# A change to a kernel

A Trainium2 kernel in raw Bass. Each change is traced through the code before it is run; then its result is given, and at the end why.

## The inputs

From the reference program:

~~~python
D_MODEL = 1024
BATCH = 1
SEQ = 512
DEPTH = 1
N_GROUPS = 4
GROUP_WIDTH = D_MODEL // N_GROUPS
HEAD_DIM = 64
GROUP_HEADS = GROUP_WIDTH // HEAD_DIM
CONV_CH = GROUP_WIDTH
CONV_WIDTH = 3
NSA_HEADS = GROUP_HEADS
CMP_LEN = 32
CMP_STRIDE = 16
SLC_LEN = 64
N_SLC = 16
WINDOW = 512
CMP_HIDDEN = GROUP_WIDTH
MLA_HEADS = GROUP_HEADS
Q_LORA = 3 * GROUP_WIDTH // 4
KV_LORA = GROUP_WIDTH // 2
NOPE_DIM = HEAD_DIM
ROPE_DIM = HEAD_DIM // 2
V_DIM = HEAD_DIM
ROPE_THETA = 10000.0
SB_HEADS = GROUP_HEADS
N_BUCKETS = 32
MAX_DISTANCE = 128
D_FF = 4 * D_MODEL
Q_BLOCK = 128
EPS = 1e-6
A_SIZES = [CONV_CH] * 3
NSA_SIZES = [NSA_HEADS * HEAD_DIM] + [HEAD_DIM] * 6 + [3 * NSA_HEADS]
MLA_SIZES = [Q_LORA, KV_LORA, ROPE_DIM]
SB_SIZES = [SB_HEADS * HEAD_DIM] * 3
IN_SIZES = A_SIZES + NSA_SIZES + MLA_SIZES + SB_SIZES
IN_COLS = sum(IN_SIZES)
f32 = jnp.float32
DEPTH_2 = 2
N_MIXERS = 2
CONV_WIDTH_2 = 31
HGRN_HEADS = 8
HGRN_DK = D_MODEL // HGRN_HEADS
CHUNK = 64
def setup_inputs(seed=0):
    out = dict(first_inputs(seed))
    for name, value in second_inputs(seed + 1).items():
        if name != "x":
            out[name + "_2"] = value
    return out
def setup_inputs(seed=0):
    import zlib
    import numpy as np
    out = dict(_drawn_inputs(seed))
    spreads = {}
    factors = {'conv_b': 6.911,
     'nsa_q_norm': 8.0,
     'nsa_k_norm': 8.0,
     'mla_q_a_norm': 7.399,
     'mla_kv_norm': 5.377,
     'mla_q_norm': 8.0,
     'mla_k_norm': 7.435,
     'out_norm_w': 3.776,
     'norm2_w': 3.689,
     'norm1_g_2': 6.578,
     'norm2_g_2': 9.257,
     'ada_b_2': 4.506,
     'conv_dw_b_2': 64.0,
     'conv_ln_g_2': 64.0,
     'conv_ln_b_2': 200.0,
     'hgrn_lb_logits_2': 8.0,
     'hgrn_gn_g_2': 26.929}
    for name, (base, spread) in spreads.items():
        noise = np.random.default_rng([zlib.crc32(name.encode()), seed]).standard_normal(out[name].shape)
        drawn = base * np.exp(spread * noise) if base else spread * noise
        out[name] = __import__('jax').numpy.asarray(drawn.astype(out[name].dtype))
    for name, factor in factors.items():
        out[name] = (out[name] * factor).astype(out[name].dtype)
    return out
~~~

## The kernel

This version passes the check below. Parts that the changes do not touch are left out, as marked.

~~~python
import math
from contextlib import ExitStack
import numpy as np
import concourse.bass as bass
from concourse import mybir
F32 = mybir.dt.float32
F32R = mybir.dt.float32r
I32 = mybir.dt.int32
BF16 = mybir.dt.bfloat16
ALU = mybir.AluOpType
ACT = mybir.ActivationFunctionType
AXX = mybir.AxisListType.X
S = 512
D = 1024
KC = 8
# ... lines 16 to 21 left out
NSPLIT = 2
# ... lines 23 to 34 left out
COFF = {}
# ... lines 36 to 39 left out
NCON = _o
# ... lines 41 to 69 left out
def interleave(*tasks):
    live = [[list(steps), n, 0] for steps, n in tasks]
    out = []
    while live:
        x = min(live, key=lambda v: (v[2] + 1) / v[1])
        x[2] += 1
        if x[0]:
            out += x[0].pop(0)
        else:
            live.remove(x)
    return out
def wide(v, *dims):
    return bass.AP(v.tensor, v.offset, [list(v.ap[0])] + [list(d) for d in dims])
class Engine:
# ... lines 84 to 86 left out
    def wait_ge(self, sem, value):
        if value > self.met.get(id(sem), 0):
            self.e.wait_ge(sem, value)
            self.met[id(sem)] = value
# ... lines 91 to 96 left out
    def load_table(self, func):
        want = TABLES.get(func)
        if want and self.table != want:
            self.table = want
            self.e.preload_act_table_set(want)
    def act(self, out, in_, func, **kw):
        self.load_table(func)
        return self.e.activation(out, in_, func, **kw)
class Names:
    pass
class Banks:
# ... lines 108 to 112 left out
        self.mm = 0
    def claim(self, key, b, readers=1, told=True):
        assert key not in self.of
        before = self.emptied[b]
        self.used[b] += told
        self.emptied[b] += readers
        self.of[key] = (b, self.used[b], self.emptied[b])
        return b, before
# ... lines 121 to 125 left out
    def full(self, key):
        b, n, _ = self.of[key]
        return self.full_[b], n
    def evac(self, key):
        b, _, n = self.of[key]
        return self.evac_[b], n
# ... lines 132 to 137 left out
def chunk(c, parts=4):
    return [[("w", c, q, parts)] for q in range(parts)]
def jobs(lo, hi):
    out = []
    for k in range(lo, hi + 3):
        turn = []
# ... lines 144 to 159 left out
    for at, step in more:
        turns[at].append(step)
    return turns
def mix_steps():
# ... lines 164 to 171 left out
    two = chunk(6) + chunk(7) + chunk(8) + chunk(9)
    two = behind(two, *((h + 2, ("rev", h)) for h in range(4)), *((h + 3, ("reve", h)) for h in range(4)), (8, ("t8add",)))
# ... lines 174 to 191 left out
    early, late = four + passes[:-9], passes[-9:]
# ... lines 193 to 196 left out
class Job:
    def __init__(self, k):
        self.k = k
        self.s, self.p, self.u = k % 2, k % 3, k % 4
        self.kind = "mla" if k < 16 else "sb" if k < 32 else "nsa"
# ... lines 202 to 204 left out
        self.h = r % 4
        self.n = 128 * (self.i + 1)
# ... lines 207 to 241 stand in the diff
NU = {"mix": 0, "ffn": 1, "conv": 2, "m0": 3, "hgrn": 4, "m1": 5, "final": 6}
HH = {n: 8 * i for i, n in enumerate(("mix", "wout", "ffn", "conv", "cout", "m0", "hgrn", "hout", "m1"))}
HL = {"mix": 0, "wout": 8, "ffn": 10, "conv": 18, "cout": 26, "m0": 34, "hgrn": 42, "hout": 50, "m1": 58}
HH_OUT = {c: n for n, c in enumerate(OUT_ORDER)}
FIRST = {"ffn": ("ffn1", 0), "conv": ("cin", 0), "m0": ("m01", 0), "hgrn": ("hin", 0), "m1": ("m11", 0)}
# ... lines 247 to 250 left out
def allocate(nc, ctx, a):
    P = Program()
    P.nc, P.a = nc, a
    def sb(name, shape, dt=F32, where=ctx):
        return where.enter_context(nc.sbuf_tensor(name, shape, dt))
    def sem(name):
        return ctx.enter_context(nc.semaphore(name))
    P.PS = [ctx.enter_context(nc.psum_tensor(f"ps{i}", [128, 512], F32)) for i in range(8)]
    P.own = {n: sem("own_" + n) for n in ("pe", "act", "dve", "sp")}
# ... lines 260 to 266 stand in the diff
    Z.out = sem("stored")
    Z.whi, Z.wlo, Z.ada, Z.mod, Z.cw1, Z.cond = (sem(n) for n in (
        "w_hi", "w_lo", "ada_col", "mod", "cw1_used", "cond"))
    Z.sq, Z.acc, Z.rs, Z.xn, Z.hh, Z.hl = (sem(n) for n in ("sq", "acc", "rs", "xn", "hh", "hl"))
    Z.sqr, Z.fh, Z.fl = (sem(n) for n in ("hid", "hid_hi", "hid_lo"))
    (Z.kr, Z.sqm, Z.bsum, Z.inv, Z.lat, Z.rot, Z.qr, Z.rq, Z.sb, Z.kk, Z.t8, Z.zeros, Z.bl, Z.pa, Z.pd, Z.lg, Z.hs,
     Z.kc, Z.cl, Z.ce, Z.cp, Z.yasq, Z.yan, Z.gr, Z.yn, Z.gate) = (sem("m_" + n) for n in (
        "kr", "sqm", "bsum", "inv", "lat", "rot", "qr", "rq", "sb", "kk", "t8", "zeros", "bl", "pa", "pd", "lg", "hs",
        "kc", "cl", "ce", "cp", "yasq", "yan", "gr", "yn", "gate"))
# ... lines 276 to 283 stand in the diff
    P.hl = sb("hl", [128, KC, S], F32R)
    P.raw = [sb(f"raw{i}", [128, KC, QC]) for i in range(NRAW)]
    P.WH = [sb(f"wh{i}", [128, KC, QC], F32R) for i in range(NSPLIT)]
    P.WL = [sb(f"wl{i}", [128, KC, QC], F32R) for i in range(NSPLIT)]
    P.vec = sb("vec", [128, NVEC])
    P.con = sb("con", [128, 384])
    P.epst = sb("epst", [128, 1])
    P.mod = sb("mod", [128, 96])
    P.ag = sb("ag", [128, 32])
    P.R = sb("R", [128, S])
    P.ident, P.ones, P.bd = P.con[:, 0:128], P.con[:, 128:256], P.con[:, 256:384]
    P.sq = [sb(f"nrm_sq{i}", [128, S]) for i in range(2)]
    P.acc = sb("nrm_acc", [128, S])
    M = P.M = Names()
    with ExitStack() as ph:
        M.y = sb("my", [128, 4, 768], where=ph)
        M.vtok = sb("mvt", [128, 4, 384], where=ph)
        M.vml = sb("mvm", [128, 4, 256], where=ph)
        M.L = [sb(f"mL{i}", [128, S], where=ph) for i in range(2)]
        M.P = [sb(f"mP{i}", [128, S], where=ph) for i in range(2)] + [P.acc]
        M.PT = [sb(f"mPT{i}", [128, S], where=ph) for i in range(2)]
        M.st1 = sb("mst", [128, 16], where=ph)
        M.tA, M.tB = P.sq
        M.sqT = [sb(f"msq{i}", [128, S], where=ph) for i in range(2)]
        M.skT = [sb(f"msk{i}", [128, S], where=ph) for i in range(2)]
        M.T8 = sb("mT8", [128, 4, S], where=ph)
        M.qn = [sb(f"mqn{i}", [128, S], where=ph) for i in range(2)]
        M.ks = sb("mks", [128, S], where=ph)
        M.kw = sb("mkw", [128, S], where=ph)
        M.kc2 = [sb(f"mkc{i}", [128, S], where=ph) for i in range(2)]
        M.G = sb("mG", [128, 4, 12], where=ph)
        M.rel = sb("mrel", [32, 4], where=ph)
        M.cw2 = sb("mcw2", [128, 2, 2, 64], where=ph)
        M.vcz = sb("mvcz", [128, 4, 64], where=ph)
        M.hd = sb("mhd", [128, 2, 2, 32], where=ph)
        M.kcT = sb("mkcT", [128, 32], where=ph)
        M.sc = sb("msc", [128, 4, 16], where=ph)
        M.ms = sb("mms", [128, 128], where=ph)
        M.mc = sb("mmc", [128, S], where=ph)
        M.qh = sb("mqh", [128, 4, S], where=ph)
        M.kh = sb("mkh", [128, 4, S], where=ph)
        M.rq = sb("mrq", [128, 2, 16], where=ph)
        M.g96 = sb("mg96", [128, 1], where=ph)
        X = P.xT
        M.cs = X[:, 0:2, :].rearrange("p a b -> p (a b)")
        M.cos, M.sin = M.cs[:, 0:S], M.cs[:, S:2 * S]
        M.wq = X[:, 2:4, :]
        M.wkv = X[:, 4, :]
        M.cq = [X[:, 5, :], X[:, 6, :]]
        M.kv = X[:, 7, :]
        Xf = X[:, 0:3, :].rearrange("p a b -> p (a b)")
        M.C = [Xf[:, 0:S + 1], Xf[:, S + 1:2 * S + 2]]
        M.SQ = [M.tA, M.P[0], M.P[1], M.L[1]]
        M.kraw = M.L[0]
        M.rot = M.PT
        M.stage = M.sqT[0]
        M.junk = M.tB[:, 0:256]
        M.yf = M.y[:, :, :].rearrange("p a b -> p (a b)")
        M.oh = [M.yf[0:32, 512:1024], M.yf[0:32, 1536:1664]]
        M.rev = M.yf[:, 2304:2432]
        M.t8 = M.T8[0:4, 0:2, :].rearrange("p a b -> p (a b)")
        qf = M.qh[:, :, :].rearrange("p a b -> p (a b)")
        kf = M.kh[:, :, :].rearrange("p a b -> p (a b)")
        M.bl = [qf[:, 496 * x:496 * x + 496].rearrange("p (a b) -> p a b", a=16) for x in range(2)]
        M.PcT = qf[:, 992:1504]
        M.Lc, M.Ok, M.Pc = (kf[:, 512 * x:512 * x + 512].rearrange("p (a b) -> p a b", a=16) for x in range(3))
        M.hid = kf[0:31, 512:768]
        M.va, M.vb = kf[:, 1536:2048], qf[:, 1504:2018]
        M.ya = M.kc2
    P.scr = nc.dram_tensor("scr", [4, 640], F32).ap()
    P.F = {}
# ... lines 355 to 375 left out
    H = P.H = Names()
    with ExitStack() as ph:
        H.y = sb("hy", [128, 8, S], where=ph)
        H.msk = sb("hmsk", [128, 7, 128], I32, ph)
        H.W = [sb(f"hW{i}", [128, 4, S], where=ph) for i in range(2)]
        H.WB = sb("hWB", [128, 2, S], where=ph)
# ... lines 382 to 391 stand in the diff
        H.omlb = sb("homlb", [128, 8], where=ph)
    P.slabs = slab_list()
    P.index = {s: n for n, s in enumerate(P.slabs)}
    P.split_order = [n for n, s in enumerate(P.slabs) if s[0] in SPLIT_KINDS]
    P.split_pos = {n: p for p, n in enumerate(P.split_order)}
    P.spent = {}
    P.early = {name: P.split_pos[P.index[slab]] + 1 for name, slab in FIRST.items()}
    P.cw1_spent = {}
    return P
def V(P, name, i=0, n=1, p=128):
# ... lines 402 to 409 left out
def pieces(P, p, part=None):
# ... lines 411 to 414 left out
def diag(x):
# ... lines 416 to 432 left out
def pe_project(pe, P, key, slab, m, need, xh=None, xl=None, M=128, order=range(KC), bank=None, parts=1):
    Z, PS = P.Z, P.PS
    p = P.split_pos[P.index[slab]]
    xh = xh or (lambda k: P.hh[:, k, :])
    xl = xl or (lambda k: P.hl[:, k, :])
    b, before = P.banks.claim_mm(key) if bank is None else P.banks.claim(key, bank)
    wh, wl = P.WH[p % NSPLIT], P.WL[p % NSPLIT]
    c = slice(128 * m, 128 * m + M)
    out = PS[b][0:M, :]
    pe.wait_ge(Z.evac[b], before)
    pe.wait_ge(Z.wlo, p + 1)
    n = len(order)
    for i, k in enumerate(order):
        for w in need(k):
            pe.wait_ge(*w)
        pe.e.matmul(out, wh[:, k, c], xh(k), start=i == 0, stop=False)
        pe.e.matmul(out, wh[:, k, c], xl(k), start=False, stop=False)
        t = pe.e.matmul(out, wl[:, k, c], xh(k), start=False, stop=i == n - 1)
        if i == n - 1:
            t.then_inc(Z.full[b], 1)
            P.spent[p] = P.banks.full(key)
        elif (i + 1) % (n // parts) == 0:
            yield
    yield
def pe_whole(*args, **kw):
    for _ in pe_project(*args, **kw):
        pass
def pe_pair(a, b):
    for _ in zip(a, b):
        pass
def pe_row_sum(pe, P, name):
    Z, n = P.Z, NU[name] + 1
    b, before = P.banks.claim_mm(("row", name))
# ... lines 466 to 470 left out
    if name in FIRST:
        b, before = P.banks.claim(("idle", name), 7, readers=0, told=False)
        pe.wait_ge(Z.evac[b], before)
        for _ in range(6):
            pe.e.matmul(P.PS[b][:, 0:384], P.ones, P.con[:, :], start=True, stop=True)
def normed(P, name):
    return lambda k: [(P.Z.hl, HL[name] + k + 1)]
def pe_out(pe, P, name, need, begun=()):
# ... lines 479 to 487 left out
    Z, F, f = P.Z, P.F[name], 32 * ("ffn", "m0", "m1").index(name)
# ... lines 489 to 498 left out
def pe_mix(pe, P):
    Z, M, PS, banks = P.Z, P.M, P.PS, P.banks
    mm, tr = pe.e.matmul, pe.e.transpose
    ident, ones = P.ident, P.ones
    live = {}
    def take(key, b, readers=1, told=True):
        _, before = banks.claim(key, b, readers=readers, told=told)
        pe.wait_ge(Z.evac[b], before)
        return PS[b], b
    def take_mm(key):
        b, before = banks.claim_mm(key)
# ... lines 510 to 514 left out
    for step in MIX_STEPS:
        kind = step[0]
        if kind == "w":
            c, q, parts = step[1:]
# ... lines 519 to 522 left out
        elif kind == "lsum":
            o, _ = take("cq", 6, told=False)
# ... lines 525 to 528 left out
            o, _ = take("kv", 7, told=False)
# ... lines 530 to 552 left out
        elif kind == "nsum":
            u = "n" + str(step[1])
            o, _ = take(u, 5 + step[1], told=False)
            x = squares(u)
            mm(o[:, :], P.bd, x[:, :], start=True, stop=True).then_inc(Z.bsum, 1)
        elif kind == "ksum":
            u = "k" + str(step[1])
            o, _ = take(u, 2 + step[1], told=False)
# ... lines 561 to 571 left out
        elif kind == "tok":
# ... lines 573 to 575 left out
            pe.wait_ge(*banks.evac(("w", c)))
            for j in range(4):
# ... lines 578 to 584 stand in the diff
                mm(o[0:4, 0:n], M.rel[:, :], M.oh[x], start=True, stop=True).then_inc(Z.full[b], 1)
        elif kind == "rev":
            o, b = take(step, 7)
            pe.wait_ge(Z.sc2, 16)
            mm(o[:, :], M.rev, M.T8[:, step[1], :], start=True, stop=True).then_inc(Z.full[b], 1)
# ... lines 590 to 613 left out
        elif kind == "av":
            J = JOBS[step[1]]
            o, _ = take(step, 6)
# ... lines 617 to 646 left out
        elif kind == "cmpt":
            x = step[1]
            o, _ = take(step, 7)
# ... lines 650 to 665 left out
        elif kind == "kcs":
            o, _ = take("kcsum", 7, told=False)
# ... lines 668 to 724 left out
def pe_conv(pe, P):
    Z, C, PS, banks = P.Z, P.C, P.PS, P.banks
    mm = pe.e.matmul
# ... lines 728 to 731 left out
    for j in range(KC):
# ... lines 733 to 735 left out
        b, before = banks.claim(("tap", j), 4 + i)
# ... lines 737 to 744 left out
    _, before = banks.claim("mean", 2)
    pe.wait_ge(Z.evac[2], before)
# ... lines 747 to 749 left out
    mm(PS[2][:, :], P.ones, C.y[:, 7, :], start=False, stop=True).then_inc(Z.full[2], 1)
    _, before = banks.claim("var", 3, told=False)
    pe.wait_ge(Z.evac[3], before)
    for j in range(KC):
        pe.wait_ge(Z.var_sq, j + 1)
        mm(PS[3][:, :], P.ones, C.sg[j % 2][:, :], start=j == 0, stop=j == 7).then_inc(Z.var, 1)
# ... lines 756 to 762 stand in the diff
        nonlocal lvl
        lvl += 1
        return 2 + (lvl - 1) % 2
    for step in HGRN_STEPS:
# ... lines 767 to 783 stand in the diff
            pe.wait_ge(Z.evac[b], before)
            pe.wait_ge(Z.ds, h + 1)
            for j in range(4):
                s = slice(j * 128, (j + 1) * 128)
                t = mm(PS[b][:, s], H.kk[:, s], H.qs[h % 2][:, s], start=True, stop=True)
            t.then_inc(Z.full[b], 1)
        elif kind == "lv":
            h, l = step[1:]
            w = level_arrays(H, h, l)
            b, before = banks.claim(step, level_bank())
            pe.wait_ge(Z.evac[b], before)
# ... lines 795 to 801 left out
        elif kind == "x128":
            h, w = step[1], level_arrays(H, step[1], 7)
            b, before = banks.claim(step, level_bank())
# ... lines 805 to 810 left out
        elif kind == "x256":
            h, w = step[1], level_arrays(H, step[1], 8)
            for d in range(2):
                b, before = banks.claim(("x256", h, d), 6 - d)
                q0 = 256 * (1 - d)
                pe.wait_ge(Z.evac[b], before)
                pe.wait_ge(Z.up, 8 * h + 8)
                pe.wait_ge(Z.sw, 8 * h + 8)
                for x in range(2):
                    j = 2 * d + x
                    t = mm(PS[b][:, x * 256:(x + 1) * 256], w[:, K1, j * 128:(j + 1) * 128], w[:, Q1, q0:q0 + 256],
                           start=True, stop=True)
                t.then_inc(Z.full[b], 1)
        elif kind == "pv":
            h = step[1]
            _, before = banks.claim(step, 5)
            pe.wait_ge(Z.evac[5], before)
# ... lines 828 to 842 stand in the diff
                _, before = banks.claim(("ns", h // 4), 7, told=False)
                pe.wait_ge(Z.evac[7], before)
            pe.wait_ge(Z.os, h + 1)
            mm(PS[7][32 * g:32 * g + 32, :], P.ones[:, 0:32], H.tmp[:, :], start=True, stop=True).then_inc(Z.ns, 1)
        elif kind == "sc":
            h, g = step[1], step[1] % 4
            _, before = banks.claim(step, 6)
            pe.wait_ge(Z.evac[6], before)
# ... lines 851 to 853 left out
        elif kind == "hout":
            begun = [pe_project(pe, P, ("hout", c), ("hout", c // 2), c % 2, normed(P, "hout"), parts=8, bank=b)
# ... lines 856 to 875 left out
def act_split(act, P, p, part=None):
    if p >= len(P.split_order):
        return
    Z, n = P.Z, P.split_order[p]
# ... lines 880 to 884 left out
def act_slab(act, P, slab, part=None):
    p = P.split_pos[P.index[slab]] + 1
    if p not in P.early.values():
        act_split(act, P, p, part)
def act_copy(act, P, key, dst, part=slice(0, 128), cols=slice(0, 512)):
# ... lines 890 to 892 left out
def act_rsqrt(act, P, b, p, n, cols=slice(0, 512)):
# ... lines 894 to 898 left out
    Z, n = P.Z, NU[name]
# ... lines 900 to 914 left out
def act_rsqrt_of(act, P, key, p, n, cols=slice(0, 512)):
    P.ln_evac = P.banks.evac(key)[1]
    act_rsqrt(act, P, P.banks.bank(key), p, n, cols)
def act_norm(act, P, name, shift=None):
    Z = P.Z
# ... lines 920 to 937 left out
    Z, F, f = P.Z, P.F[name], 32 * ("ffn", "m0", "m1").index(name)
# ... lines 939 to 967 left out
        act.did(act.act(o, o, ACT.Ln, scale=1.0 / n, bias=P.epst[0:p, :]))
# ... lines 969 to 972 left out
def act_mix(act, P):
    Z, M, PS, banks = P.Z, P.M, P.PS, P.banks
# ... lines 975 to 980 left out
    for step in MIX_STEPS:
        kind = step[0]
        if kind == "w":
            c, q, parts = step[1:]
# ... lines 985 to 1201 left out
def act_conv(act, P):
    Z, C, PS, banks = P.Z, P.C, P.PS, P.banks
    def gate(j):
# ... lines 1205 to 1231 left out
def act_swap(act, P, h, l):
    Z, H, B = P.Z, P.H, 2 ** l
    if l:
        act.wait_ge(Z.up, 8 * h + l)
        act.wait_ge(*P.banks.full(("lv", h, l - 1)))
    else:
        act.wait_ge(Z.w, 2 * h + 2)
        if h:
            act.wait_ge(*P.banks.full(("x128", h - 1)))
    dst, src = level_arrays(H, h, l + 1)[:, 0:2, :], H.W[h % 2][:, K2:Q2 + 1, :]
    run = [[S, 2], [4 * B, 128 // B], [1, 2 * B]]
    act.act(wide(dst[:, 0, B:B + 1], *run), wide(src[:, 0, B:B + 1], *run), ACT.Copy).then_inc(Z.sw, 1)
def act_hgrn(act, P):
    Z, H, PS, banks = P.Z, P.H, P.PS, P.banks
    act.wait_ge(Z.lbd, 1)
    act.act(H.lb[:, :], H.lb[:, :], ACT.Sigmoid).then_inc(Z.lb, 1)
    for step in HGRN_STEPS:
# ... lines 1249 to 1257 stand in the diff
            b = banks.bank(key)
            act.wait_ge(*banks.full(key))
            if w == 0:
                if h >= 2:
                    act.wait_ge(*banks.full(("x256", h - 2, 1)))
                act.act(H.qs[i][:, :], PS[b][:, :], ACT.Sigmoid).then_inc(Z.qsig, 1)
            elif w in (1, 2):
                act.act(H.F[i][:, w - 1, :], PS[b][:, :], ACT.Sigmoid).then_inc(Z.f, 1)
# ... lines 1266 to 1285 stand in the diff
            if h:
                act.wait_ge(*banks.full(("pv", h - 1)))
            b = banks.bank(step)
            act.act(diag(H.AT), PS[b][:, :].rearrange("p (j t) -> p j t", j=4), ACT.Copy).then_inc(Z.evac[b], 1)
        elif kind == "lv":
            act_swap(act, P, *step[1:])
        elif kind == "x128":
# ... lines 1293 to 1295 left out
            act.act(wide(H.AT[:, 0, 128:129], [2 * S + 256, 2], [S - 128, 2], [1, 128]),
                    PS[b][:, :].rearrange("p (a x t) -> p a x t", a=2, x=2), ACT.Copy).then_inc(Z.evac[b], 1)
        elif kind == "x256":
            for d in range(2):
# ... lines 1300 to 1302 left out
                act.act(H.AT[:, 2 * d:2 * d + 2, q0:q0 + 256], PS[b][:, :].rearrange("p (x t) -> p x t", x=2),
                        ACT.Copy).then_inc(Z.evac[b], 1)
        elif kind == "pv":
            h = step[1]
            act.wait_ge(*banks.full(step))
            if h:
# ... lines 1309 to 1317 stand in the diff
            if n == 3:
                act.wait_ge(*banks.full(("sc", 3)))
# ... lines 1320 to 1326 stand in the diff
                act.wait_ge(Z.y7, 1)
            else:
                act.wait_ge(*banks.evac(("sc", h)))
            act.act(P.hh[:, h, :], H.y[:, h, :], ACT.Copy).then_inc(Z.hh, 1)
    act.load_table(ACT.Ln)
# ... lines 1332 to 1339 left out
    Z = P.Z
# ... lines 1341 to 1362 left out
def dve_split(dve, P, p, part=None):
    if p >= len(P.split_order):
        return
    Z, n = P.Z, P.split_order[p]
# ... lines 1367 to 1372 left out
def dve_slab(dve, P, slab, part=None):
    p = P.split_pos[P.index[slab]] + 1
    if p not in P.early.values():
        dve_split(dve, P, p, part)
def dve_sum_squares(dve, P, name, c):
    Z, n = P.Z, NU[name]
# ... lines 1379 to 1382 left out
def dve_norm(dve, P, name, gain, shift=None):
    Z, n = P.Z, NU[name]
# ... lines 1385 to 1412 left out
def dve_out(dve, P, name, after, gate=None):
# ... lines 1414 to 1418 left out
def dve_ffn(dve, P, name, after, gate=None):
    Z, F, f = P.Z, P.F[name], 32 * ("ffn", "m0", "m1").index(name)
# ... lines 1421 to 1459 left out
        for w, (gname, sc) in enumerate((("g1", 8), ("g2", 32))):
# ... lines 1461 to 1465 left out
def dve_mix(dve, P):
    Z, M, PS, banks = P.Z, P.M, P.PS, P.banks
# ... lines 1468 to 1472 left out
    for step in MIX_STEPS:
        kind = step[0]
        if kind == "w":
            c, q, parts = step[1:]
# ... lines 1477 to 1531 left out
        elif kind == "qk":
# ... lines 1533 to 1539 left out
            if J.soft:
# ... lines 1541 to 1554 left out
                if J.kind == "mla":
                    dve.wait_ge(*banks.evac(step))
# ... lines 1557 to 1563 stand in the diff
            n = J.n
            C, p = M.C[J.s], M.P[J.p][:, 0:n]
# ... lines 1566 to 1704 left out
def dve_conv(dve, P):
    Z, C, PS, banks = P.Z, P.C, P.PS, P.banks
# ... lines 1707 to 1709 left out
    def gate(j):
# ... lines 1711 to 1754 left out
    for j in range(KC + 1):
        if j < KC:
            tt(C.y[:, j, :], C.y[:, j, :], P.R[:, :], ALU.mult).then_inc(Z.yr, 1)
        if j:
            dve.wait_ge(Z.hh, HH["cout"] + j)
            tt(P.hl[:, j - 1, :], C.pr[(j - 1) % 2][:, :], P.hh[:, j - 1, :].bitcast(F32),
               ALU.subtract).then_inc(Z.hl, 1)
    dve_out(dve, P, "cout", "m0", lambda c: mcol(P, 0, 2, c))
def dve_hgrn(dve, P):
    Z, H, PS, banks = P.Z, P.H, P.PS, P.banks
    tt, ts, stt = dve.e.tensor_tensor, dve.e.tensor_scalar, dve.e.scalar_tensor_tensor
    dve.e.tensor_tensor(H.lb[:, :], V(P, "lb", 8, 8), V(P, "lb", 0, 8), ALU.subtract).then_inc(Z.lbd, 1)
    dve.wait_ge(Z.lb, 1)
    dve.did(ts(H.omlb[:, :], H.lb[:, :], -1.0, 1.0, ALU.mult, ALU.add))
    def step_up(h, l):
        B, n = 2 ** l, S >> l
        w, now, new = H.W[h % 2], level_arrays(H, h, l), level_arrays(H, h, l + 1)
        off = S - (S >> (l - 1)) if l else 0
        f = H.T[:, :, off:off + n] if l else H.F[h % 2][:, :, :]
# ... lines 1774 to 1781 stand in the diff
        if l < 7:
            dve.wait_ge(Z.sw, 8 * h + l + 1)
            tt(inner(w[:, K2, :], B), inner(now[:, K1, :], B), totals(f, n, 0, 1, 3, 0, B), ALU.mult)
            t = tt(inner(w[:, Q2, :], B), inner(now[:, Q1, :], B), totals(f, n, 0, 0, 3, 1, B), ALU.mult)
        t.then_inc(Z.up, 1)
        if l < 7:
            tv = f.rearrange("p d (n two) -> p d n two", two=2)
            to = off + n if l else 0
            dve.did(tt(H.T[:, :, to:to + n // 2], tv[:, :, :, 0], tv[:, :, :, 1], ALU.mult))
    def place(h, l):
        b = banks.bank(("lv", h, l))
        dve.wait_ge(*banks.full(("lv", h, l)))
        dve.wait_ge(*banks.evac(("diag", h)))
        dve.wait_ge(Z.mask, 16)
        if l:
            dve.wait_ge(*banks.evac(("lv", h, l - 1)))
        dve.e.copy_predicated(diag(H.AT), wide(H.msk[:, l, :], [0, 4], [1, 128]),
                              PS[b][:, :].rearrange("p (j t) -> p j t", j=4)).then_inc(Z.evac[b], 1)
    for step in HGRN_STEPS:
# ... lines 1801 to 1809 stand in the diff
            b = banks.bank(key)
            if w == 0:
                dve.wait_ge(Z.qsig, h + 1)
                tt(H.qs[i][:, :], H.qs[i][:, :], PS[b][:, :], ALU.mult).then_inc(Z.evac[b], 1)
            elif w in (1, 2):
# ... lines 1815 to 1824 left out
                   ALU.mult).then_inc(Z.w, 1)
                if w == 2:
# ... lines 1827 to 1833 stand in the diff
            h, l = step[1:]
            step_up(h, l)
            if l:
                place(h, l - 1)
# ... lines 1838 to 1847 stand in the diff
            else:
                dve.wait_ge(Z.rs, RS["y7"])
                stt(y, PS[5][:, :], V(P, "gn", h), P.R[:, :], ALU.mult, ALU.mult).then_inc(Z.evac[5], 1)
                dve.wait_ge(*banks.evac(("pv", 7)))
                tt(y, y, H.sg[i][:, :], ALU.mult).then_inc(Z.y7, 1)
        elif kind == "sc":
# ... lines 1854 to 1856 left out
            dve.wait_ge(*banks.evac(("pv", h)))
# ... lines 1858 to 1867 left out
    Z = P.Z
# ... lines 1869 to 1889 left out
def sync_program(e, P):
    sp = Engine(e, P.own["sp"])
    Z, M, C, H, a, banks = P.Z, P.M, P.C, P.H, P.a, P.banks
    dma = sp.e.dma_start
# ... lines 1894 to 1903 left out
        kind, i = P.slabs[n]
        dma(P.raw[n % NRAW][:, :, :], a[kind][i]).then_inc(Z.ring[n % NRAW], 16)
    def shifts(j):
# ... lines 1907 to 1910 left out
        for g in range(4):
            for s in range(4):
                dma(C.u4[i][32 * s:32 * s + 32, g, :],
                    C.u[i][32 * g:32 * g + 32, s:s + S + 4 * NG - 4]).then_inc(Z.u4[i], 16)
    def con(name, n):
        return a["con"][:, COFF[name]:COFF[name] + n]
    dma(P.con[:, :], a["con"][:, 0:384]).then_inc(Z.con, 16)
    dma(P.vec[:, :], a["vec"]).then_inc(Z.con, 16)
    for c in range(KC):
# ... lines 1920 to 1928 stand in the diff
    dma(M.mc[:, 384:512], con("mc", 128)).then_inc(Z.mla, 16)
    sp.wait_ge(Z.xn, 8)
    dma(M.cs, con("cos", 2 * S)).then_inc(Z.mla, 16)
    dma(M.wq, a["wq"]).then_inc(Z.mla, 16)
    dma(M.wkv, a["wkv"]).then_inc(Z.mla, 16)
    for n in range(NRAW, len(P.slabs)):
        if P.slabs[n - NRAW] == ("win", 10):
            sp.wait_ge(Z.pd, 16)
            for c in range(KC):
                dma(P.xT[:, c, :], a["xT"][c]).then_inc(Z.x, 16)
# ... lines 1939 to 1963 left out
def build(nc, a):
    with ExitStack() as ctx:
        P = allocate(nc, ctx, a)
        block = ctx.enter_context(nc.Block())
        @block.tensor
        def _(e):
            tensor_program(e, P)
        @block.scalar
        def _(e):
            scalar_program(e, P)
        @block.vector
        def _(e):
            vector_program(e, P)
        @block.sync
        def _(e):
            sync_program(e, P)
def _cols(w, c):
    r = w.shape[0] // 1024
    return np.ascontiguousarray(
        w.reshape(r, 8, 128, c, 256).transpose(0, 3, 2, 1, 4).reshape(r * c, 128, 8, 256))
# ... lines 1984 to 1988 left out
def constants():
    con = np.zeros((128, NCON), np.float32)
# ... lines 1991 to 1998 left out
    con[:, COFF["cos"]:COFF["cos"] + 512] = np.tile(np.cos(ang), (8, 1))
    con[:, COFF["sin"]:COFF["sin"] + 512] = np.tile(np.concatenate([-np.sin(ang), np.sin(ang)]), (4, 1))
# ... lines 2001 to 2008 left out
def lay(x):
# ... lines 2010 to 2014 left out
    ab, ac, au, nq, kc, vc, ks, vs, kw, vw, ng, cq, ckv, kr, sq, sk, sv = (
        w[:, o[i]:o[i + 1]] for i in range(17))
    sw = np.concatenate([kr[:, 16:], kr[:, :16]], 1)
# ... lines 2018 to 2026 left out
    f["ffn1"] = _cols(g["ffn_w1"][0], 16)
    f["ffn2"] = _cols(g["ffn_w2"][0], 4)
    f["m01"] = _cols(g["mlp_w1_2"][0], 16)
    f["m02"] = _cols(g["mlp_w2_2"][0], 4)
    f["m11"] = _cols(g["mlp_w1_2"][1], 16)
    f["m12"] = _cols(g["mlp_w2_2"][1], 4)
    ci = g["conv_w_in_2"][0].reshape(1024, 2, 8, 128).transpose(0, 2, 1, 3).reshape(1024, 2048)
# ... lines 2034 to 2040 stand in the diff
    f["c"] = np.ascontiguousarray(g["c_2"])
    vec = np.zeros((128, NVEC), np.float32)
    def put(name, v, i=0):
        vec[:v.shape[0], VOFF[name] + i:VOFF[name] + i + v.shape[1]] = v
    def cols(v):
        return v.reshape(-1, 128).T
# ... lines 2047 to 2099 left out
~~~

## The check

Each version is built for the chip and then run in the instruction-level simulator with its race detector on. The run must end, and the outputs must be finite and agree with the reference within bounds. A version can fail by a data race, a semaphore race, a deadlock, NaN or inf, wrong values, a read of memory that it has not written, or a refusal by the build. The simulator fills memory that was never written with NaN and refuses most reads of bytes that still belong to an earlier tile.

## Change 1, to the kernel above

~~~diff
--- before.py
+++ after.py
@@ -207,35 +207,34 @@
         self.soft = self.kind != "sb"
 JOBS = [Job(k) for k in range(64)]
 def hgrn_steps():
-    def project(h):
-        return [[("h", h, w, q)] for w in range(5) for q in range(8)]
-    def attend(h):
-        return ([[("diag", h)]] + [[("lv", h, l)] for l in range(7)] +
-                [[("x128", h)], [("x256", h)], [("pv", h)]])
-    early = []
-    for h in range(7):
-        turn = [("scs", 3)] if h == 0 else [("sc", h + 3)] if h < 4 else []
-        early += [turn + [("part", h), ("ho", 0, h), ("ho", 1, h)], [("ho", 2, h), ("ho", 3, h)]]
-    early[0].insert(0, ("hout",))
-    scales = [[("scs", 4)]] + [[("sc", h)] for h in range(4)]
-    def merged(h):
-        turns, steps, held = project(h + 1), [], []
-        for step, n in ((("diag", h), 0), (("lv", h, 0), 4), (("lv", h, 1), 4), (("lv", h, 2), 4), (("lv", h, 3), 4),
-                        (("lv", h, 4), 4), (("lv", h, 5), 4), (("lv", h, 6), 4), (("x128", h), 4), (("x256", h), 3),
-                        (("pv", h), 2), (("ns", h), 3)):
-            steps.append([step] + held)
+    def project(h, *which):
+        return [[("h", h, w, q)] for w in which for q in range(8)]
+    def scores(h):
+        return [("diag", h)] + [("lv", h, l) for l in range(7)] + [("x128", h), ("x256", h), ("pv", h)]
+    def merged(h, more):
+        turns, steps, held = project(h, 3) + project(h + 1, 0, 1, 2), [], [("g", h, 2)]
+        for step, n in zip([None] + scores(h) + [("ns", h)], (4, 1, 4, 3, 3, 3, 3, 3, 3, 2, 2, 1, 0)):
+            steps.append(([step] if step else []) + held)
             held = []
             for _ in range(n):
                 steps.append(turns.pop(0))
                 _, g, w, q = steps[-1][0]
-                if q == 7:
+                if q == 7 and (g, w) != (h + 1, 2):
                     held = [("g", g, w)]
-        return steps + [held]
-    out = [x for turns in zip(project(0)[0:8], project(0)[8:16]) for t in turns for x in t] + [("g", 0, 0), ("g", 0, 1)]
-    out += [x for w in range(2, 5) for t in project(0)[8 * w:8 * w + 8] + [[("g", 0, w)]] for x in t]
+        return interleave((steps, len(steps)), *([(more, 8)] if more else []))
+    out = [("v", 0, 0), ("v", 0, 1), ("v", 1, 0), ("v", 1, 1)]
+    out += [x for w in range(3) for t in project(0, w) + [[("g", 0, w)] if w < 2 else []] for x in t]
     for h in range(7):
-        out += interleave((merged(h), 52), *([(scales, 8)] if h == 4 else []))
-    return out + interleave((attend(7), 13), (early, 17)) + [("part", 7)]
+        out += merged(h, [[("scs", 4)]] + [[("sc", g)] for g in range(4)] if h == 4 else [])
+    begun = [[("ho", c, h), ("ho", c + 1, h)] for h in range(7) for c in (0, 2)]
+    parts = [[("part", h)] for h in range(4)] + [[("sc", h), ("part", h)] for h in range(4, 7)]
+    last = scores(7)
+    gate = [x for t in project(7, 3) for x in t]
+    out += gate[:4] + [("g", 7, 2)] + last[:1] + gate[4:] + [("g", 7, 3), ("hout",), ("scs", 3)] + last[1:2]
+    out += parts[0] + parts[1] + last[2:3] + begun[0] + parts[2] + begun[1] + last[3:4] + begun[2] + parts[3] + begun[3]
+    out += last[4:5] + begun[4] + parts[4] + last[5:6] + begun[5] + parts[5] + last[6:7] + begun[6] + parts[6]
+    out += last[7:8] + begun[7] + last[8:9] + begun[8] + last[9:10] + begun[9] + last[10:11] + begun[10]
+    return out + [("y7",)] + [x for t in begun[11:] for x in t] + [("part", 7)]
 HGRN_STEPS = hgrn_steps()
 RS = {n: i + 1 for i, n in enumerate((
     "mix", "ffn", "conv", "var", "m0", "hgrn", "sc0", "sc4", "y7", "m1", "final"))}
@@ -260,7 +259,7 @@
     Z = P.Z = Names()
     Z.full, Z.evac = [sem(f"full{b}") for b in range(8)], [sem(f"evac{b}") for b in range(8)]
     P.banks = Banks(Z.full, Z.evac)
-    Z.x, Z.con, Z.mla, Z.ns, Z.oh, Z.sc, Z.sc2, Z.mask = (sem(n) for n in (
+    Z.x, Z.con, Z.mla, Z.nsin, Z.oh, Z.sc, Z.sc2, Z.mask = (sem(n) for n in (
         "x_in", "con_in", "mla_in", "ns_in", "oh_in", "scr_out", "scr_in", "mask_in"))
     Z.cond_in = [sem(f"cond_in{i}") for i in range(2)]
     Z.ring = [sem(f"ring{i}") for i in range(NRAW)]
@@ -276,8 +275,8 @@
     (Z.dg, Z.y, Z.ysum, Z.yc, Z.var_sq, Z.var, Z.yr, Z.ys, Z.taps) = (sem("c_" + n) for n in (
         "dg", "y", "ysum", "yc", "var_sq", "var", "yr", "ys", "taps_in"))
     Z.u4 = [sem(f"c_shifts_in{i}") for i in range(2)]
-    (Z.qsig, Z.f, Z.w, Z.gsig, Z.ds, Z.up, Z.os, Z.ns, Z.y7, Z.lbd, Z.lb, Z.sw) = (sem("h_" + n) for n in (
-        "qsig", "f", "w", "gsig", "ds", "up", "os", "ns", "y7", "lbd", "lb", "sw"))
+    (Z.vw, Z.qsig, Z.f, Z.w, Z.gsig, Z.ds, Z.up, Z.os, Z.ns, Z.y7, Z.lbd, Z.lb, Z.sw) = (sem("h_" + n) for n in (
+        "values_half", "qsig", "f", "w", "gsig", "ds", "up", "os", "ns", "y7", "lbd", "lb", "sw"))
     Z.xo, Z.eps = sem("x_out"), sem("eps")
     P.xT = sb("xT", [128, KC, S])
     P.hh = sb("hh", [128, KC, S], F32R)
@@ -382,10 +381,8 @@
         H.F = [sb(f"hF{i}", [128, 2, S], where=ph) for i in range(2)]
         H.T = sb("hT", [128, 2, S], where=ph)
         H.qs = [sb(f"hq{i}", [128, S], where=ph) for i in range(2)]
-        H.vt = [sb(f"hv{i}", [128, 4, 128], where=ph) for i in range(2)]
         H.sg = [sb(f"hs{i}", [128, S], where=ph) for i in range(2)]
         H.tmp = sb("htmp", [128, S], where=ph)
-        H.tv = sb("htv", [128, S], where=ph)
         H.kk = sb("hkk", [128, S], where=ph)
         H.AT = sb("hA", [128, 4, S], where=ph)
         H.lb = sb("hlb", [128, 8], where=ph)
@@ -578,7 +575,7 @@
                 t = tr(o[:, j * p:(j + 1) * p], src[0:p, j * 128:(j + 1) * 128], ident[0:p, 0:p])
             t.then_inc(Z.full[b], 1)
         elif kind == "bias":
-            pe.wait_ge(Z.ns, 48)
+            pe.wait_ge(Z.nsin, 48)
             pe.wait_ge(Z.oh, 48)
             for x, n in enumerate((512, 128)):
                 o, b = take(("bias", x), 2 + x)
@@ -756,7 +753,7 @@
     pe_out(pe, P, "cout", normed(P, "cout"))
 def pe_hgrn(pe, P):
     Z, H, PS, banks = P.Z, P.H, P.PS, P.banks
-    mm, tr = pe.e.matmul, pe.e.transpose
+    mm = pe.e.matmul
     live = {}
     lvl = 0
     def level_bank():
@@ -767,17 +764,34 @@
         kind = step[0]
         if kind == "h":
             h, w, q = step[1:]
-            c = 5 * h + w
+            c = 4 * h + w
             if q == 0:
-                live[c] = pe_project(pe, P, ("h", h, w), ("hin", c // 2), c % 2, normed(P, "hgrn"), parts=8)
+                live[c] = pe_project(pe, P, ("h", h, w), ("hin", 4 + c // 2), c % 2, normed(P, "hgrn"), parts=8)
             next(live[c])
-            if w == 3 and q == 7:
-                _, before = banks.claim(("vT", h), 4)
-                pe.wait_ge(Z.evac[4], before)
-                pe.wait_ge(*banks.evac(("h", h, 3)))
+        elif kind == "v":
+            x, half = step[1:]
+            p = P.split_pos[P.index[("hin", 2 * x + half)]]
+            wh, wl = (w[p % NSPLIT][:, :, :].rearrange("p (k two) c -> p k (two c)", two=2) for w in (P.WH, P.WL))
+            if half == 0:
                 for j in range(4):
-                    t = tr(PS[4][:, j * 128:(j + 1) * 128], H.tv[:, j * 128:(j + 1) * 128], P.ident)
-                t.then_inc(Z.full[4], 1)
+                    _, before = banks.claim(("v", x, j), 2 + j)
+                    pe.wait_ge(Z.evac[2 + j], before)
+            pe.wait_ge(Z.wlo, p + 1)
+            for i, j in [(i, j) for i in range(4) for j in range(4)] if half == 0 else \
+                    [(i, j) for j in range(4) for i in range(4)]:
+                k, tok = 4 * half + i, slice(128 * j, 128 * j + 128)
+                for w in normed(P, "hgrn")(k):
+                    pe.wait_ge(*w)
+                mm(PS[2 + j][:, :], P.hh[:, k, tok], wh[:, i, :], start=k == 0, stop=False)
+                mm(PS[2 + j][:, :], P.hl[:, k, tok], wh[:, i, :], start=False, stop=False)
+                t = mm(PS[2 + j][:, :], P.hh[:, k, tok], wl[:, i, :], start=False, stop=k == 7)
+                if k == 7:
+                    t.then_inc(Z.full[2 + j], 1)
+            if half == 0:
+                t.then_inc(Z.vw, 1)
+                P.spent[p] = (Z.vw, x + 1)
+            else:
+                P.spent[p] = banks.full(("v", x, 3))
         elif kind == "diag":
             h = step[1]
             b, before = banks.claim(step, level_bank())
@@ -828,15 +842,15 @@
             pe.wait_ge(*banks.evac(("lv", h, 6)))
             pe.wait_ge(*banks.evac(("x256", h, 0)))
             pe.wait_ge(*banks.evac(("x256", h, 1)))
-            pe.wait_ge(*banks.evac(("vT", h)))
+            pe.wait_ge(*banks.evac(("v", h // 4, 3)))
             for j in range(4):
-                t = mm(PS[5][:, :], H.vt[h % 2][:, j, :], H.AT[:, j, :], start=j == 0, stop=j == 3)
+                t = mm(PS[5][:, :], H.y[:, h, 128 * j:128 * j + 128], H.AT[:, j, :], start=j == 0, stop=j == 3)
             t.then_inc(Z.full[5], 1)
-            if h == 7:
-                _, before = banks.claim("y7", 6)
-                pe.wait_ge(Z.evac[6], before)
-                pe.wait_ge(Z.os, 8)
-                mm(PS[6][:, :], P.ones, H.tmp[:, :], start=True, stop=True).then_inc(Z.full[6], 1)
+        elif kind == "y7":
+            _, before = banks.claim("y7", 6)
+            pe.wait_ge(Z.evac[6], before)
+            pe.wait_ge(Z.os, 8)
+            mm(PS[6][:, :], P.ones, H.tmp[:, :], start=True, stop=True).then_inc(Z.full[6], 1)
         elif kind == "ns":
             h, g = step[1], step[1] % 4
             if g == 0:
@@ -1249,9 +1263,9 @@
         kind = step[0]
         if kind == "h":
             h, w, q = step[1:]
-            i, c = h % 2, 5 * h + w
+            i, c = h % 2, 4 * h + w
             if q == 0 and c % 2 == 0:
-                act_slab(act, P, ("hin", c // 2))
+                act_slab(act, P, ("hin", 4 + c // 2))
             if q < 7:
                 continue
             key = ("h", h, w)
@@ -1266,20 +1280,20 @@
                 k = by_side(H.W[i], K1, K2) if w == 1 else by_side(H.W[i], K2, K1)
                 act.act(k, even_odd(PS[b][:, :]), ACT.Sigmoid,
                         scale=-1.0).then_inc(Z.evac[b], 1)
-            elif w == 3:
-                if h:
-                    act.wait_ge(*banks.full(("vT", h - 1)))
-                act.act(H.tv[:, :], PS[b][:, :], ACT.Copy).then_inc(Z.evac[b], 1)
-                act.wait_ge(*banks.full(("vT", h)))
-                if h >= 2:
-                    act.wait_ge(*banks.full(("pv", h - 2)))
-                act.act(H.vt[i][:, :, :], PS[4][:, :].rearrange("p (j d) -> p j d", j=4), ACT.Copy).then_inc(Z.evac[4], 1)
             else:
                 if h >= 2:
                     act.wait_ge(*banks.evac(("pv", h - 2)))
                 act.act(H.sg[i][:, :], PS[b][:, :], ACT.Sigmoid).then_inc(Z.gsig, 1)
                 if h == 7:
                     act.load_table(ACT.Ln)
+        elif kind == "v":
+            x, half = step[1:]
+            act_slab(act, P, ("hin", 2 * x + half))
+            if half:
+                for j in range(4):
+                    act.wait_ge(*banks.full(("v", x, j)))
+                    act.act(H.y[:, 4 * x:4 * x + 4, 128 * j:128 * j + 128],
+                            PS[2 + j][:, :].rearrange("p (h d) -> p h d", h=4), ACT.Copy).then_inc(Z.evac[2 + j], 1)
         elif kind == "diag":
             h = step[1]
             act.wait_ge(*banks.full(step))
@@ -1309,9 +1323,11 @@
                 act.wait_ge(Z.ns, h)
             act.act(H.tmp[:, :], PS[5][:, :], ACT.Square).then_inc(Z.os, 1)
             if h == 7:
-                act.wait_ge(*banks.full("y7"))
-                act.wait_ge(*banks.full(("sc", 6)))
-                act_rsqrt_of(act, P, "y7", 128, 128)
+                act.load_table(ACT.Ln)
+        elif kind == "y7":
+            act.wait_ge(*banks.full("y7"))
+            act.wait_ge(*banks.full(("sc", 6)))
+            act_rsqrt_of(act, P, "y7", 128, 128)
         elif kind == "scs":
             n = step[1]
             act.wait_ge(Z.ns, 4 if n == 4 else 7)
@@ -1320,7 +1336,7 @@
             act_rsqrt_of(act, P, ("ns", 0 if n == 4 else 1), 32 * n, 128)
         elif kind == "hout":
             act_slab(act, P, ("hout", 0))
-            act.wait_ge(*banks.full(("h", 7, 4)))
+            act.wait_ge(*banks.full(("h", 7, 3)))
         elif kind == "part":
             h = step[1]
             if h == 7:
@@ -1557,7 +1573,7 @@
                     dve.wait_ge(*banks.evac("rq"))
                     tt(low, low, M.rq[:, 0, 4 * J.h + J.i:4 * J.h + J.i + 1], ALU.mult).then_inc(Z.sb, 1)
             else:
-                dve.wait_ge(Z.ns, 48)
+                dve.wait_ge(Z.nsin, 48)
                 tt(PS[b][:, n - 128:n], PS[b][:, n - 128:n], M.ms[:, :], ALU.add).then_inc(Z.lg, 1)
         elif kind == "scan":
             J = JOBS[step[1]]
@@ -1774,8 +1790,10 @@
         if l:
             dve.wait_ge(Z.up, 8 * h + l)
             dve.wait_ge(*banks.full(("lv", h, l - 1)))
-        elif h:
-            dve.wait_ge(*banks.full(("x128", h - 1)))
+        else:
+            dve.wait_ge(Z.w, 2 * h + 2)
+            if h:
+                dve.wait_ge(*banks.full(("x128", h - 1)))
         dve.settle()
         tt(outer(new[:, K1, :], B), outer(now[:, K1, :], B), totals(f, n, 1, 0, 1, 1, B), ALU.mult)
         t = tt(outer(new[:, Q1, :], B), outer(now[:, Q1, :], B), totals(f, n, 1, 1, 1, 0, B), ALU.mult)
@@ -1801,9 +1819,11 @@
         kind = step[0]
         if kind == "h":
             h, w, q = step[1:]
-            c = 5 * h + w
+            c = 4 * h + w
             if q == 3:
-                dve_slab(dve, P, ("hin", c // 2), c % 2)
+                dve_slab(dve, P, ("hin", 4 + c // 2), c % 2)
+        elif kind == "v":
+            dve_slab(dve, P, ("hin", 2 * step[1] + step[2]))
         elif kind == "g":
             h, w = step[1:]
             i, key = h % 2, ("h", h, w)
@@ -1827,7 +1847,7 @@
                     if h:
                         dve.wait_ge(*banks.full(("diag", h - 1)))
                     tt(H.kk[:, :], W[:, K1, :], W[:, K2, :], ALU.add).then_inc(Z.ds, 1)
-            elif w == 4:
+            elif w == 3:
                 dve.wait_ge(Z.gsig, h + 1)
                 tt(H.sg[i][:, :], H.sg[i][:, :], PS[b][:, :], ALU.mult).then_inc(Z.evac[b], 1)
         elif kind == "lv":
@@ -1838,10 +1858,11 @@
         elif kind == "x128":
             step_up(step[1], 7)
             place(step[1], 6)
-        elif kind == "ns" or step == ("pv", 7):
-            h, i = step[1], step[1] % 2
+        elif kind in ("ns", "y7"):
+            h = 7 if kind == "y7" else step[1]
+            i = h % 2
             y = H.y[:, h, :]
-            dve.wait_ge(*banks.evac(("h", h, 4)))
+            dve.wait_ge(*banks.evac(("h", h, 3)))
             if h < 7:
                 dve.wait_ge(Z.os, h + 1)
                 stt(y, PS[5][:, :], V(P, "gn", h), H.sg[i][:, :], ALU.mult, ALU.mult).then_inc(Z.evac[5], 1)
@@ -1920,9 +1941,9 @@
         dma(P.xT[:, c, :], a["xT"][c]).then_inc(Z.x, 16)
     for n in range(NRAW):
         slab(n)
-    dma(M.ms[:, :], con("ms", 128)).then_inc(Z.ns, 16)
-    dma(M.rel[:, :], a["rel"]).then_inc(Z.ns, 16)
-    dma(M.cw2[:, :, :, :], a["cw2"]).then_inc(Z.ns, 16)
+    dma(M.ms[:, :], con("ms", 128)).then_inc(Z.nsin, 16)
+    dma(M.rel[:, :], a["rel"]).then_inc(Z.nsin, 16)
+    dma(M.cw2[:, :, :, :], a["cw2"]).then_inc(Z.nsin, 16)
     dma(M.rev, con("rev", 128)).then_inc(Z.oh, 16)
     dma(M.oh[0], a["con"][0:32, COFF["oh"]:COFF["oh"] + 512]).then_inc(Z.oh, 16)
     dma(M.oh[1], a["con"][0:32, COFF["oh"] + 512:COFF["oh"] + 640]).then_inc(Z.oh, 16)
@@ -2034,7 +2055,9 @@
     f["cin"] = _cols(ci, 8)
     f["cout"] = _cols(g["conv_w_out_2"][0], 4)
     hi = g["hgrn_w_in_2"][0].reshape(1024, 5, 8, 128).transpose(0, 2, 1, 3).reshape(1024, 5120)
-    f["hin"] = _cols(hi, 20)
+    hi = hi.reshape(1024, 8, 5, 128)
+    hv = hi[:, :, 3].reshape(2, 4, 128, 2, 512).transpose(3, 0, 2, 1, 4).reshape(4, 128, 8, 256)
+    f["hin"] = np.concatenate([hv, _cols(np.ascontiguousarray(hi[:, :, [0, 1, 2, 4]]).reshape(1024, 4096), 16)])
     f["hout"] = _cols(g["hgrn_w_out_2"][0], 4)
     ada = g["ada_w_2"].transpose(0, 2, 1).reshape(48, 2, 128, 1024).transpose(0, 2, 1, 3)
     f["ada"] = np.ascontiguousarray(ada.reshape(48, 128, 8, 256))
~~~

### Trace

1. The diff, hunk by hunk.
- `hgrn_steps`: four projections per head instead of five, four `("v", x, half)` steps in front, gate (w=3) moved into its own head's turn, new `("y7",)`, tail written by hand.
- `allocate`: the DMA semaphore is `Z.nsin`, `Z.vw` is added, `H.vt` and `H.tv` go.
- `pe_mix`, `dve_mix`, `sync_program`: waits and increments of 48 move to `Z.nsin`.
- `pe_hgrn`: `c = 4h + w`, slab `4 + c // 2`; "v" fills banks 2..5; `pv` reads `H.y`; `y7` is split off.
- `act_hgrn`: "v" evacuates into `H.y`; the w=3 transpose path goes; `y7` and `hout` change.
- `dve_hgrn`: a `Z.w` wait at level 0, slab index, gate w=3, `y7`.
- Host: `hin` is 4 value slabs plus 16.

2. `merged`: `project(h, 3) + project(h + 1, 0, 1, 2)` gives 8 + 24 = 32 turns. Counts (4,1,4,3,3,3,3,3,3,2,2,1,0) are 13 entries summing to 32. The zip has None, 11 scores and ns, also 13. No pop fails and no turn is lost. For head h: `g h 2`, gate q0-3, diag, q4, lv0, q5-7 and (h+1,0) q0, lv1 with `g h 3`, and so on. (h+1,0) q7 falls after lv3, (h+1,1) q7 after lv5, (h+1,2) q7 after pv. `g (h+1) 2` is skipped by `!= (h + 1, 2)` and opens the next merged; for head 7 it is written after `gate[:4]`.

3. The tail. `begun` has 14 entries; 0..10 are placed by name and 11..13 follow y7. `parts` 0..6 are all placed. `begun[2h]` needs part h: part 0 and 1 precede begun 0, part 2 precedes begun 1, part 3 precedes begun 3, part 4 follows begun 4, which belongs to h=2. Part 5 comes before begun 6, part 6 before begun 7, so begun 8, 10 and 12 (h=4,5,6) have theirs. `last[0..10]` are all used. `sc` 4, 5, 6 come after `("scs", 3)`. The list is complete and ordered.

4. Host layout. `hi[:, :, 3]` is [1024, 8, 128]; `reshape(2, 4, 128, 2, 512)` is (half, k, p, x, col), and transpose gives (x, half, p, k, col), so slab `2x + half` holds [p, 4, 512] stored as [p, 8, 256]. The kernel's `"p (k two) c -> p k (two c)"` restores [p, 4, 512], a contiguous merge. Kernel `k = 4 * half + i` agrees. The other columns are 8 heads × 4 × 128 = 4096, 16 slabs, chunk `4h + w`; slab `4 + c // 2` ends at 4 + 15 = 19. Total 20, as before.

5. Value matmuls. Stationary `P.hh[:, k, tok]` is 128×128, moving `wh[:, i, :]` is 512 columns, both F32R; output is one 2 KiB bank. Out rows are tokens, columns (head, d). `start=k == 0` occurs once per bank, at half 0, i=0. Does the start of bank 3 disturb bank 2? The Trainium skill's PSUM page says `first_mm` clears only the bank holding the output, so no. Banks stay open across the halves, and nothing else is claimed between `("v",x,0)` and `("v",x,1)`. Stop and `full` come at k=7.

6. Slab recycling. ACT at `v(0,0)` skips hin1 (`P.early`). At `v(0,1)` it splits hin2, whose two-slot predecessor is hin0, spent at `(Z.vw, 1)`, raised by the last matmul of half 0. `v(1,0)` splits hin3 against `full(("v",0,3))`; `v(1,1)` splits hin4 against `(Z.vw, 2)`; `h(0,0)` q0 splits hin5 against `full(("v",1,3))`. Does PE `v(1,0)` wait on an evacuation behind an ACT wait? ACT evacuates x=0 inside `v(0,1)`, after a wait on vw 1, already met, and waits on `full(("v", 0, j))`, raised by PE's own `v(0,1)`. No cycle. TensorE completes matmuls in order, so one increment covers the half. The split bodies are left out; their use of `P.spent` is inferred from `NSPLIT = 2`.

7. `H.y` as the value store. Written: `H.y[:, 4x:4x+4, 128j:...]` from `"p (h d) -> p h d"`, j = 0..3, x = 0..1, covering all 8×512. Read: `H.y[:, h, 128j:128j+128]` as [token, d], the shape `vt` had. PE waits `evac(("v", h // 4, 3))`, the last of four ACT writes; ScalarE is strict FIFO, so the earlier three precede. Is `H.y[:, h]` overwritten before pv h finishes reading? DVE `stt(y, ...)` waits `Z.os, h + 1`, raised by the Square that waited `full(("pv", h))`. For head 7 it waits `Z.rs`, behind `full("y7")`, behind `Z.os` 8. `sc` g touches only its own head after `evac(("pv", g))`. Heads 4..7 keep their values until used.

8. Is `H.y` still an earlier phase's memory when ACT writes it? The first write waits `full(("v",0,0))`, whose matmuls waited for all eight `Z.hl` counts of the hgrn norm, past the m0 output. The removed buffers only lower later offsets; those tiles are written later still.

9. `Z.ns`. Before, the name was bound twice, so the h_ns semaphore carried 48 from DMAs and the hgrn waits passed at once. Now they are real. PE increments once per ns step, 0..6, total 7. ACT pv h waits h (at most 7); `scs 4` waits 4 inside merged(4), after ns 3; `scs 3` waits 7 after merged(6). PE ns(4) claims bank 7 and waits for the `scs 4` evacuation, which the interleave puts well before it: first at 1/8 against 45 steps. No deadlock. Whether an omitted line still waits for 48 on `Z.ns` cannot be seen; the printed mix waits were all moved.

10. Projection banks. Order w0,w1,w2,w3 with evacuation by DVE g0, ACT, ACT, DVE g3. If `claim_mm` (body left out) alternates two banks, (h,2) needs g(h,0), listed at lv4 while (h,2) q0 follows lv6. (h+1,1) needs g(h,3), listed at lv1, and starts after lv3. DVE at lv1 waits `full(("lv", h, 0))`, earlier on PE, and ACT's swap of that level and diag copy, which wait for nothing later on PE. No cycle. Claims drop from 40 to 32, both even, so parity afterwards is unchanged.

11. Level 0 on DVE. g(h,2) now sits close before lv0 with W freshly written. The new `dve.wait_ge(Z.w, 2 * h + 2)` covers this read-after-write, needed since the Trainium skill's Vector page says the DRAIN does not make one safe. `Z.w` counts two per head, so head 7 waits 16 of 16. ACT's swap waits the same value.

12. Gate. ACT w=3 writes `H.sg[i]` after `evac(("pv", h - 2))`; DVE g(h,3) waits `gsig` h+1; ns waits `evac(("h", h, 3))`, at lv1 of the same turn. Head 7's last Sigmoid precedes the Ln load, and no Sigmoid follows it.

13. Overwriting `P.hh`. Parts follow `("hout",)`, where ACT waits `full(("h", 7, 3))`, the last reader of `P.hh` and, through PE order, of every value read. DVE writes `hl` only after `Z.hh`. hout0 is split at c=30 and 31 (slab 19 + 1), and hout1 waits on slab 19's spent mark.

14. `y7`. PE claims bank 6 after x256(7,0) and sc 6, waits `Z.os` 8. ACT waits full y7 and `full(("sc", 6))` before rewriting `P.R`. DVE reads bank 5 after `Z.rs`, so after ACT's Square of the same bank: no collision. The rsqrt order stays sc0, sc4, y7. The hout banks are left out; bank 4, if among them, was last evacuated at `("v",1,2)`, and bank 7 at `scs 3`, both before begun 0.

15. Weighing. No fault was found in step counts, slab indices, layouts or orderings. The riskiest new access is keeping the values in `H.y` while DVE writes outputs into the same tile; `dve.wait_ge(Z.os, h + 1)`, and `Z.rs` for head 7, close it. The remaining doubt lies in omitted lines that may still name `Z.ns` or old keys. The forecast is a pass.

Verdict before the run: it passes the check (chance of passing: 87 in 100).

### Result

The version passed the check. It also gave the right result on a Trainium2 chip.

## Why change 1 passed

A near version failed with a data race:

~~~text
RaceCondition: Single-core race (core 0)
READ(hW0) without proper synchronization with prior op WRITE(hW0) which is DVE instruction #1197, but this READ is only synchronized with DVE instructions through #1196.
Prior Instruction I-13881 : DVE TensorTensor wait:S[own_dve]>=214 out=[dt.float32@hW0_set+512:[[2048, 128], [1025, 2], [2, 256]]] in=[dt.float32@hq0_set:[[512, 128], [1, 2], [2, 256]], dt.float32@hF0_set+512:[[1024, 128], [1, 2], [2, 256]]] op=AluOpType.mult  update:S[h_w]++1
[cut]
~~~

From that version to this one:

~~~diff
--- before.py
+++ after.py
@@ -260,5 +260,5 @@
     Z.full, Z.evac = [sem(f"full{b}") for b in range(8)], [sem(f"evac{b}") for b in range(8)]
     P.banks = Banks(Z.full, Z.evac)
-    Z.x, Z.con, Z.mla, Z.ns, Z.oh, Z.sc, Z.sc2, Z.mask = (sem(n) for n in (
+    Z.x, Z.con, Z.mla, Z.nsin, Z.oh, Z.sc, Z.sc2, Z.mask = (sem(n) for n in (
         "x_in", "con_in", "mla_in", "ns_in", "oh_in", "scr_out", "scr_in", "mask_in"))
     Z.cond_in = [sem(f"cond_in{i}") for i in range(2)]
@@ -576,5 +576,5 @@
             t.then_inc(Z.full[b], 1)
         elif kind == "bias":
-            pe.wait_ge(Z.ns, 48)
+            pe.wait_ge(Z.nsin, 48)
             pe.wait_ge(Z.oh, 48)
             for x, n in enumerate((512, 128)):
@@ -1574,5 +1574,5 @@
                     tt(low, low, M.rq[:, 0, 4 * J.h + J.i:4 * J.h + J.i + 1], ALU.mult).then_inc(Z.sb, 1)
             else:
-                dve.wait_ge(Z.ns, 48)
+                dve.wait_ge(Z.nsin, 48)
                 tt(PS[b][:, n - 128:n], PS[b][:, n - 128:n], M.ms[:, :], ALU.add).then_inc(Z.lg, 1)
         elif kind == "scan":
@@ -1791,6 +1791,8 @@
             dve.wait_ge(Z.up, 8 * h + l)
             dve.wait_ge(*banks.full(("lv", h, l - 1)))
-        elif h:
-            dve.wait_ge(*banks.full(("x128", h - 1)))
+        else:
+            dve.wait_ge(Z.w, 2 * h + 2)
+            if h:
+                dve.wait_ge(*banks.full(("x128", h - 1)))
         dve.settle()
         tt(outer(new[:, K1, :], B), outer(now[:, K1, :], B), totals(f, n, 1, 0, 1, 1, B), ALU.mult)
@@ -1940,7 +1942,7 @@
     for n in range(NRAW):
         slab(n)
-    dma(M.ms[:, :], con("ms", 128)).then_inc(Z.ns, 16)
-    dma(M.rel[:, :], a["rel"]).then_inc(Z.ns, 16)
-    dma(M.cw2[:, :, :, :], a["cw2"]).then_inc(Z.ns, 16)
+    dma(M.ms[:, :], con("ms", 128)).then_inc(Z.nsin, 16)
+    dma(M.rel[:, :], a["rel"]).then_inc(Z.nsin, 16)
+    dma(M.cw2[:, :, :, :], a["cw2"]).then_inc(Z.nsin, 16)
     dma(M.rev, con("rev", 128)).then_inc(Z.oh, 16)
     dma(M.oh[0], a["con"][0:32, COFF["oh"]:COFF["oh"] + 512]).then_inc(Z.oh, 16)
~~~

The weakest point is the distance on DVE between `("g", h, 2)` and level 0. The new schedule opens `merged(h)` with `held = [("g", h, 2)]`, so the last write of `H.W` comes shortly before `step_up(h, 0)` reads it. The line that holds is `dve.wait_ge(Z.w, 2 * h + 2)`: `Z.w` rises twice per head, at w=1 and w=2.

The near version lacks that line. Its message names the write: a DVE TensorTensor into `hW0` from `hq0` and `hF0` with `S[h_w]++1`, #1197, while the read is synchronized only through #1196. The reader is cut off; it is likely the level-0 multiply on DVE, since the trace notes that ACT's swap already waits on `Z.w`. The `nsin` hunks do not touch `hW0`.

The rule is in the message and in the Trainium skill's Vector page: the DRAIN does not make a same-engine read-after-write safe.

In the earlier kernel `("g", h, 2)` was listed before `("x128", h - 1)`. For h ≥ 1, `place(h - 1, 6)` in that later step therefore likely covered it: PE's pv waits on its `evac`, ACT's Square on `full(("pv", h - 1))`, and DVE's `("ns", h - 1)` on `Z.os`, all before level 0 of head h. What covered head 0 is not visible.

The trace in hindsight. The forecast was right, and step 11 decided it: it quotes the new `Z.w` wait and names the read-after-write that it covers. One remark in step 8 is false: of the tiles moved to lower offsets it says that they are written later than `H.y`, but `act_hgrn` writes `H.lb` with its Sigmoid before its first "v" step. The run shows no fault from it. Step 15 ranks the values kept in `H.y` as the riskiest access, while the near version's run points at `H.W`. Steps 6, 10 and 14 rest partly on left-out bodies: the slab splits, `claim_mm` and the hout banks. The pass settles for the simulator the doubt about omitted lines still using `Z.ns` or old keys; the chip's right result is separate evidence.

To carry over. When a schedule change moves a DVE write closer to its DVE reader, or past the step whose semaphore used to cover it, check that the reader still waits on an increment raised by that write or by a later DVE compute instruction, directly or through another engine that waited on one, or that an explicit drain stands between.
